# A change to a kernel

A Trainium2 kernel in Tile. Each change is traced through the code before it is run; then its result is given, and at the end why.

## The inputs

From the reference program:

~~~python
D_MODEL = 1024
BATCH = 1
SEQ = 256
DEPTH = 2
N_MIXERS = 2
N_A_LAYERS = (DEPTH + 1) // 2
N_B_LAYERS = DEPTH // 2
EPS = 1e-6
D_FF = ((8 * D_MODEL // 3 + 127) // 128) * 128
A_DK = 128
A_DV = 128
A_HEADS = D_MODEL // A_DK
A_CONV = 4
A_CHUNK = 64
B_HD = 64
B_HEADS = D_MODEL // B_HD
B_KV_HEADS = 4
B_WINDOW = 128
B_BLOCK = 128
DEPTH_2 = 1
HEAD_DIM = 64
ATTN_Q_HEADS = D_MODEL // (2 * HEAD_DIM)
ATTN_KV_HEADS = ATTN_Q_HEADS // 4
ATTN_GROUP = ATTN_Q_HEADS // ATTN_KV_HEADS
ATTN_WIDTH = ATTN_Q_HEADS * HEAD_DIM
KV_WIDTH = ATTN_KV_HEADS * HEAD_DIM
WINDOW = 128
BLOCK = 128
ROPE_THETA = 500000.0
ROT_DIM = HEAD_DIM // 4
RWKV_HEADS = D_MODEL // (2 * HEAD_DIM)
RWKV_WIDTH = RWKV_HEADS * HEAD_DIM
DECAY_RANK = 64
ICLR_RANK = 64
GATE_RANK = 128
N_BRANCH = 2
D_FF_2 = 4 * D_MODEL
PLE_DIM = 256
NORM_EPS = 1e-6
GN_EPS = 64e-5
O_Q = 0
O_K = O_Q + ATTN_WIDTH
O_V = O_K + KV_WIDTH
O_RWKV = O_V + KV_WIDTH
O_GATE = O_RWKV + RWKV_COLS
_drawn_inputs = setup_inputs
def setup_inputs(seed=0):
    out = dict(first_inputs(seed))
    for name, value in second_inputs(seed + 1).items():
        if name != "x":
            out[name + "_2"] = value
    return out
def setup_inputs(seed=0):
    import zlib
    import numpy as np
    out = dict(_drawn_inputs(seed))
    spreads = {}
    factors = {'ffn1_norm': 3.741,
     'ffn2_norm': 4.946,
     'a_out_norm': 4.998,
     'b_sinks': 8.577,
     'q_norm_2': 8.0,
     'k_norm_2': 8.0,
     'sink_2': 8.0,
     'w2_2': 4.435,
     'k_k_2': 4.038,
     'k_a_2': 3.266,
     'lnx_w_2': 3.857,
     'lnx_b_2': 8.0,
     'norm_ple_2': 26.328,
     'b_b_in': 6.519,
     'b_b_out': 6.877}
    for name, (base, spread) in spreads.items():
        noise = np.random.default_rng([zlib.crc32(name.encode()), seed]).standard_normal(out[name].shape)
        drawn = base * np.exp(spread * noise) if base else spread * noise
        out[name] = __import__('jax').numpy.asarray(drawn.astype(out[name].dtype))
    for name, factor in factors.items():
        out[name] = (out[name] * factor).astype(out[name].dtype)
    return out
~~~

## The kernel

This version passes the check below. Parts that the changes do not touch are left out, as marked.

~~~python
from contextlib import ExitStack
from itertools import chain as chained
import numpy as np
import concourse.bass as bass
import concourse.tile as tile
from concourse import mybir
F32 = mybir.dt.float32
F32R = mybir.dt.float32r
AF = mybir.ActivationFunctionType
ALU = mybir.AluOpType
PSUM = bass.MemoryType.PSUM
P = 128
D = 1024
KT = D // P
NFF = 22
EPS = 1e-6
NEG = -1e30
VEC_COLS = {}
def _vec_layout():
    at = 0
    for name, n in (
        ("ffn1_0", 8), ("ffn1_1", 8), ("mix_0", 8), ("mix_1", 8), ("ffn2_0", 8), ("ffn2_1", 8),
        ("norm_mix", 8), ("norm_ffn", 8), ("norm_ple", 8), ("conv", 96), ("b_qk", 10),
        ("mu", 14), ("a0", 8), ("k_k", 4), ("k_a", 4), ("r_k", 8), ("final", 8),
        ("lnx_w", 4), ("lnx_b", 4), ("out_norm", 1),
    ):
        VEC_COLS[name] = (at, n)
        at += n
    return at
VEC_N = _vec_layout()
ROW_COLS = {}
def _row_layout():
    at = 0
    for name, n in (
        ("final", 1024), ("b_out", 1024), ("b_v", 256), ("dt", 8), ("A_log", 8),
        ("sinks_b", 16), ("sink_2", 8), ("w0", 1024),
        ("qk_norm", 128),
    ):
        ROW_COLS[name] = (at, n)
        at += n
    return at
ROW_N = _row_layout()
def _consts():
# ... lines 44 to 62 left out
    for d in range(2):
        m = np.zeros((P, 2, P), np.float32)
        for step in range(2):
# ... lines 66 to 70 left out
            m[:, step] = np.where(direct[None, :], at[:, None] <= at[None, :], at[:, None] < at[None, :])
        rw.append((f"m{d}", m.reshape(P, 2 * P)))
    groups["scan"] = rw
    half = 8
# ... lines 75 to 81 left out
        at = 0
# ... lines 83 to 87 left out
CONSTS, CONST_COLS = _consts()
def program(tc, a, out, stages=None):
    with ExitStack() as ctx:
        _program(ctx, tc, a, out, stages)
def _program(ctx, tc, a, out, stages):
    nc = tc.nc
    def on(name):
        return stages is None or name in stages
    cpool = ctx.enter_context(tc.tile_pool(name="const", bufs=1))
    wpool = ctx.enter_context(tc.tile_pool(name="weights", bufs=1))
    hpool = ctx.enter_context(tc.tile_pool(name="acts", bufs=1))
    psA = ctx.enter_context(tc.tile_pool(name="psA", bufs=4, space=PSUM))
    psB = ctx.enter_context(tc.tile_pool(name="psB", bufs=4, space=PSUM))
    def bank(pool=None):
        pool = pool or psB
        return pool.tile([P, 512], F32, tag="A" if pool is psA else "B", name="bank")
    x = [[cpool.tile([P, 512], F32, tag=f"x{h}{n}", name=f"x{h}{n}") for n in range(2)] for h in range(2)]
# ... lines 105 to 107 left out
    cst = {}
    def consts(pool, group):
        v = a["c_" + group]
        cst[group] = pool.tile(list(v.shape), F32, tag="c_" + group, name="c_" + group)
        nc.sync.dma_start(cst[group], v)
    consts(cpool, "base")
    vec = cpool.tile([P, VEC_N], F32, tag="vec", name="vec")
    nc.sync.dma_start(vec, a["vec"])
    def C(name):
        g, o, n = CONST_COLS[name]
        return cst[g][:, o:o + n]
    def V(name):
        o, n = VEC_COLS[name]
        return vec[:, o:o + n]
    def load_row(pool, name, tag=None):
        o, n = ROW_COLS[name]
        t = pool.tile([P, n], F32, tag=tag or "row_" + name, name="row_" + name)
        nc.sync.dma_start(t, a["rows"][0, o:o + n].partition_broadcast(P))
        return t
    ident, ones = C("ident"), C("ones")
    mhalf = cpool.tile([P, 16], F32, tag="mhalf", name="mhalf")
    nc.vector.memset(mhalf, -0.5)
    def weights(ap, pool=None, pieces=1):
        n = ap.shape[-1]
        raw = wpool.tile([P, n], F32, tag="raw", bufs=3, name="raw")
        nc.sync.dma_start(raw, ap)
        hi, lo = ((pool or wpool).tile([P, n], F32R, tag=t, bufs=5, name=t) for t in ("wh", "wl"))
        for i in range(pieces):
            c = slice(i * n // pieces, (i + 1) * n // pieces)
            nc.scalar.copy(hi[:, c], raw[:, c])
            nc.vector.tensor_tensor(lo[:, c], raw[:, c], hi.bitcast(F32)[:, c], ALU.subtract)
        return hi, lo
    def mm3(o, l, r, start, stop, **kw):
        nc.tensor.matmul(o, l[0], r[0], start=start, stop=False, **kw)
        nc.tensor.matmul(o, l[0], r[1], start=False, stop=False, **kw)
        nc.tensor.matmul(o, l[1], r[0], start=False, stop=stop, **kw)
    def mm(o, lhsT, rhs, start=True, stop=True, **kw):
        nc.tensor.matmul(o, lhsT, rhs, start=start, stop=stop, **kw)
    def rsqrt(o, in_, n):
        nc.gpsimd.tensor_tensor(o, in_, mhalf[:, :n], ALU.pow)
    def rsqrt_dve(o, in_, n):
        y, h, q = (hpool.tile([P, n], F32, tag=f"rsq{j}", bufs=2, name="rsq") for j in range(3))
        I32 = mybir.dt.int32
        nc.vector.tensor_scalar(y.bitcast(I32), in_.bitcast(I32), -0.5, 1597463007.0, ALU.mult, ALU.add)
        nc.vector.tensor_scalar(h, in_, -0.5, None, ALU.mult)
        for j in range(3):
            nc.vector.tensor_tensor(q, y, y, ALU.mult)
            nc.vector.tensor_tensor(q, q, h, ALU.mult)
            nc.vector.scalar_tensor_tensor(o if j == 2 else y, q, 1.5, y, ALU.add, ALU.mult)
    def split_act(src, n, tag="aT", bufs=3, scale=None, pool=None):
        hi, lo = ((pool or hpool).tile([P, n], F32R, tag=tag + t, bufs=bufs, name=tag) for t in "hl")
        if scale is None:
            nc.scalar.copy(hi, src)
            nc.vector.tensor_tensor(lo, src, hi.bitcast(F32), ALU.subtract)
        else:
            nc.scalar.activation(hi, src, AF.Copy, scale=scale)
            nc.vector.scalar_tensor_tensor(lo, src, scale, hi.bitcast(F32), ALU.mult, ALU.subtract)
        return hi, lo
    class norm_T:
        def __init__(self, wn):
            self.wn, self.t = wn, []
            self._half()
            close()
        def __len__(self):
            return KT
        def __getitem__(self, k):
            if k >= 3 and len(self.t) < KT:
                self._half()
            return self.t[k]
        def _half(self):
            for _ in range(KT // 4):
                ps, k0 = bank(), len(self.t)
                for q in range(2):
                    n, c = divmod(k0 + q, 4)
                    for h in range(2):
                        nc.tensor.transpose(ps[:, q * 256 + h * P:q * 256 + (h + 1) * P], x[h][n][:, c * P:(c + 1) * P], ident)
                for q in range(2):
                    hi = hpool.tile([P, 256], F32R, tag="hTh", bufs=8, name="hTh")
                    lo = hpool.tile([P, 256], F32R, tag="hTl", bufs=8, name="hTl")
                    src, w = ps[:, q * 256:(q + 1) * 256], self.wn[:, k0 + q:k0 + q + 1]
                    nc.scalar.activation(hi, src, AF.Copy, scale=w)
                    nc.vector.scalar_tensor_tensor(lo, src, w, hi.bitcast(F32), ALU.mult, ALU.subtract)
                    self.t.append((hi, lo))
    def norm_stats():
        st = hpool.tile([P, 8], F32, tag="nstat", bufs=2, name="nstat")
        for n in range(2):
            for h in range(2):
                junk = hpool.tile([P, 512], F32, tag="junk", bufs=1, name="junk")
                nc.scalar.activation(junk, x[h][n], AF.Square, accum_out=st[:, n * 2 + h:n * 2 + h + 1])
        nc.vector.tensor_tensor(st[:, 4:6], st[:, 0:2], st[:, 2:4], ALU.add)
        nc.vector.tensor_scalar(st[:, 4:6], st[:, 4:6], 1.0 / D, EPS, ALU.mult, ALU.add)
        rstd = hpool.tile([P, 2], F32, tag="rstd", bufs=2, name="rstd")
        rsqrt(rstd, st[:, 4:6], 2)
        return rstd
    def across(rstd):
        ps = bank()
        for h in range(2):
            dg = hpool.tile([P, P], F32, tag="dg", bufs=2, name="dg")
            nc.vector.tensor_scalar(dg, ident, rstd[:, h:h + 1], None, ALU.mult)
            mm(ps[:, h * P:(h + 1) * P], ones, dg)
        rb = hpool.tile([P, 256], F32, tag="rb", bufs=1, name="rb")
        nc.scalar.copy(rb, ps[:, :256])
        return rb
    def token_steps(hT, blocks, n, accs):
        per = 1024 // n
        for i, ap in enumerate(blocks):
            w = weights(ap)
            for q in range(per):
                k = per * i + q
                for h in range(2):
                    mm3(accs[h][:, :n], [t[:, h * P:(h + 1) * P] for t in hT[k]],
                        [t[:, q * n:(q + 1) * n] for t in w], k == 0, k == len(hT) - 1)
                    yield 3 * n / 2400, 0
    def token_major(hT, blocks, n, pool=None):
        accs = [bank(pool or psA) for _ in range(2)]
        for _ in token_steps(hT, blocks, n, accs):
            pass
        return accs
    def channel_steps(hT, ap, ps):
        w = weights(ap)
        for k in range(KT):
            mm3(ps, [t[:, k * P:(k + 1) * P] for t in w], hT[k], k == 0, k == KT - 1)
            yield 0.32, 0
    def channel_major(hT, ap, pool=None):
        ps = bank(pool)[:, :256]
        for _ in channel_steps(hT, ap, ps):
            pass
        return ps
    def weave(chains, fill=(), share=0.0, ahead=200, slack=1.0):
        fill = iter(fill)
        now, owed, left = 0.0, 0.0, [[0.0, i, c] for i, c in enumerate(chains)]
        while left:
            e = min(left, key=lambda e: e[:2])
# ... lines 241 to 258 left out
    class Residual:
        def __init__(self, total, scale=None, hold=3):
            self.acc = None
            self.total, self.scale, self.hold = total, scale, hold
            self.i, self.held = 0, []
        def _mms(self, i, aT, w, n):
            for h in range(2):
                mm3(self.acc[h][n], [t[:, h * P:(h + 1) * P] for t in aT],
                    [t[:, n * 512:(n + 1) * 512] for t in w], i == 0, i == self.total - 1)
        def add(self, aT, w):
            i = self.i
            self.i += 1
            if self.acc is None:
                self.acc = [[bank(psA) for _ in range(2)] for _ in range(2)]
            if i < self.total - self.hold:
                for n in range(2):
                    self._mms(i, aT, w, n)
                return
            self.held.append((i, aT, w))
            if self.i == self.total:
                self._half(0)
                opened.append(self)
        def _half(self, n):
            for e in self.held:
                self._mms(*e, n)
            for h in range(2):
                if self.scale is None:
                    nc.vector.tensor_tensor(x[h][n], self.acc[h][n], x[h][n], ALU.add)
                else:
                    sc = self.scale if isinstance(self.scale, float) else self.scale[:, h:h + 1]
                    nc.vector.scalar_tensor_tensor(x[h][n], self.acc[h][n], sc, x[h][n], ALU.mult, ALU.add)
    opened = []
    def close():
        while opened:
            opened.pop()._half(1)
    def ffn(w, wn, own, hold=4, at=2):
        hT = norm_T(wn)
        rb = None
        half = hpool.tile([P, 2], F32, tag="half", bufs=2, name="half")
        res = Residual(NFF, half, hold)
        pend = None
        for j in range(NFF):
            g, u, d = (weights(w[j, :, i * 1024:(i + 1) * 1024], own if i == 2 and j >= at else None, 2) for i in range(3))
            ps = bank()
            for k in range(KT):
                for i, t in enumerate((g, u)):
                    mm3(ps[:, i * 256:(i + 1) * 256], [z[:, k * P:(k + 1) * P] for z in t], hT[k],
                        k == 0 and i == 0, k == KT - 1, skip_group_check=True)
            if rb is None:
                rstd = norm_stats()
                nc.vector.tensor_scalar(half, rstd, 0.5, None, ALU.mult)
                rb = across(rstd)
            gs = hpool.tile([P, 256], F32, tag="gs", bufs=2, name="gs")
            nc.vector.tensor_tensor(gs, ps[:, 0:256], rb, ALU.mult)
            nc.scalar.activation(gs, gs, AF.Silu)
            av = hpool.tile([P, 256], F32, tag="av", bufs=2, name="av")
            nc.vector.tensor_tensor(av, ps[:, 256:512], gs, ALU.mult)
            if pend:
                res.add(*pend)
            pend = (split_act(av, 256, bufs=hold + 1, pool=own), d)
        res.add(*pend)
    q32 = [slice(32 * r, 32 * r + 32) for r in range(4)]
    def inverse_scratch(tl, nu):
        un = tl([nu, 136], "iun")
        nc.vector.tensor_copy(un, C("unit").unsqueeze(1).to_broadcast([P, nu, 136]))
        return un
    def tri_inverse(tl, Lc, off, nu, sign, unit, X, ydst=None):
        W = nu * 32
        uv = lambda y: y.rearrange("p (u s) -> p u s", u=nu)
        uf = lambda y: y.rearrange("p u s -> p (u s)")
        halves = lambda y: y.rearrange("p u (a s) -> p u a s", a=2)
        grid = lambda m: C(m).unsqueeze(1).unsqueeze(3).to_broadcast([P, nu, 2, 16])
        op = ALU.subtract if sign > 0 else ALU.add
        Lm, Ld = tl([nu, 32], "iLm"), tl([nu, 16], "iLd")
        nc.vector.tensor_tensor(halves(Lm), halves(Lc), grid("nhalf" if sign > 0 else "half"), ALU.mult)
        nc.vector.tensor_tensor(Ld, Lm[:, :, 0:16], Lm[:, :, 16:32], ALU.add)
        Yc = tl([nu, 16], "iYc")
        for k in range(16):
            o = k * (k + 1) // 2
            if k:
                row = tl([nu, 16], "irow", 3)[:, :, 0:k]
                nc.vector.stream_shuffle(row, Ld[:, :, 0:k], [i // 16 * 16 + k for i in range(32)])
                nc.vector.tensor_tensor(unit[:, :, o:o + k], row, Yc[:, :, 0:k], ALU.mult)
            nc.vector.tensor_reduce(Yc[:, :, k], unit[:, :, o:o + k + 1], mybir.AxisListType.X, ALU.add)
        Y, Xt = tl([nu, 32], "iY"), tl([nu, 32], "iX")
        nc.vector.tensor_tensor(halves(Y), Yc.unsqueeze(2).to_broadcast([P, nu, 2, 16]), grid("half"), ALU.mult)
        nc.vector.transpose(uf(Xt), uf(Y))
        yield 0, 14.0
        ps = bank()
        for u in range(nu):
            for r in q32:
                mm(ps[r, u * 32:u * 32 + 32], Lc[r, u], Y[r, u])
        T = tl([nu, 32], "iT")
        nc.vector.tensor_tensor(T, uv(ps[:, :W]), C("lev4").unsqueeze(1).to_broadcast([P, nu, 32]), ALU.mult)
        yield 0.15 * nu, 1.6
        ps = bank()
# ... lines 355 to 364 left out
        T = tl([nu, 32], "iT")
        ps = bank()
# ... lines 367 to 369 left out
        for l in low:
            nc.scalar.copy(T[l], uv(ps[l, :W]))
        for i, r in enumerate(q32):
            c = slice(i % 2 * 32, i % 2 * 32 + 32)
            nc.scalar.copy(X[r, :, c], Xt[r])
            if ydst:
                nc.scalar.copy(ydst(r)[:, :, c], Y[r])
        yield 0.08 * nu, 1.6
        ps = bank()
# ... lines 379 to 388 left out
    def deltanet():
        H, HG, HEAD_LAG = 8, 4, 9.5
        GATES_AT = (8,)
        SC = P ** -0.5
        hT = norm_T(V("mix_0"))
        with tc.tile_pool(name="delta", bufs=1) as dp:
            def tl(shape, tag, bufs=1, dt=F32):
                return dp.tile([P] + list(shape), dt, tag=tag, bufs=bufs, name=tag)
            def col(tag):
                return tl([2, H], "c_" + tag)
            def flat(t):
                return t.rearrange("p c h -> p (c h)")
# ... lines 401 to 403 left out
            dt, alog = (load_row(dp, n) for n in ("dt", "A_log"))
            wba = tl([KT * 16], "wba")
            nc.sync.dma_start(wba, a["a_w_ba"])
            consts(dp, "inv")
            wbah, wbal = tl([KT * 16], "wbah", dt=F32R), tl([KT * 16], "wbal", dt=F32R)
            nc.scalar.copy(wbah, wba)
            nc.vector.tensor_tensor(wbal, wba, wbah.bitcast(F32), ALU.subtract)
            beta, e, g, z, G, eG, kd, rq = (col(n) for n in ("beta", "e", "g", "z", "G", "eG", "kd", "rq"))
            tiles = [[tl([8, P], n, 2) for n in ("GA", "GL")] for gr in range(2)]
            rb = rstd = None
            decayed = []
            def setup():
                nonlocal rb, rstd
                pb = bank()
                for k in range(KT):
                    mm3(pb[:16, :256], [t[:, k * 16:(k + 1) * 16] for t in (wbah, wbal)], hT[k], k == 0, k == KT - 1)
                rstd = norm_stats()
                yield 2.6, 0
                if rb is None:
                    rb = across(rstd)
                baT = dp.tile([16, 256], F32, tag="baT", name="baT")
                nc.scalar.copy(baT, pb[:16, :256])
                yield 0.2, 0.8
                ps = bank()
                for c in range(2):
                    nc.tensor.transpose(ps[:, c * 16:(c + 1) * 16], baT[:, c * P:(c + 1) * P], ident[:16, :16])
                ba = tl([2, 16], "ba")
                for c in range(2):
# ... lines 432 to 449 left out
                yield 0.1, 3.0
                for gr, (GA, GL) in enumerate(tiles):
                    for c in range(2):
                        gt = tl([HG, P], ("S1", "qs")[c])
# ... lines 454 to 463 left out
                        yield 0.85, 2.0
                    decayed.append(gr)
            conv = V("conv").rearrange("p (t j) -> p t j", j=4)
            unit = inverse_scratch(tl, 8)
# ... lines 468 to 471 left out
            def project(h, i, dst):
                ps = bank(psA)[:, :256]
                nonlocal rb
                yield from channel_steps(hT, a["a_w_qkv"][h, i], ps)
                if rb is None:
                    rb = across(rstd)
                xp = tl([260], "xp", 2)
                nc.vector.memset(xp[:, 0:3], 0.0)
                nc.vector.tensor_tensor(xp[:, 3:259], ps, rb, ALU.mult)
                acc = tl([256], "cacc", 2)
                cw = conv[:, i * 8 + h]
# ... lines 483 to 488 left out
            groups = []
            for gr, (GA, GL) in enumerate(tiles):
                s = Group()
                groups.append(s)
                s.gr, s.A, s.L, s.K, s.Q, s.done = gr, GA, GL, [], [], [0, 0, 0]
                s.R = tl([8, P], "R", 2)
                s.kdt = tl([HG, P], "kdt", 2)
                s.b2e = tl([2, HG], "b2e", 2)
                s.rb = tl([2, HG], "rb", 2)
            def stream():
                late, t = [], 0.0
                def run(gen):
                    nonlocal t
                    for r in gen:
                        t += r[0]
                        yield r
                        while late and late[0][0] <= t and len(decayed) > late[0][2].gr:
                            f = late.pop(0)
                            f[1](*f[2:])
                            yield 0.8, 0
                todo = [(gr, i, hh) for gr, i in ((0, 1), (1, 1), (0, 2), (0, 0), (1, 2), (1, 0)) for hh in range(HG)]
                for n, (gr, i, hh) in enumerate(todo):
                    if n in GATES_AT:
                        yield from run(gates(GATES_AT.index(n)))
                    s, h = groups[gr], HG * gr + hh
                    dst = tl([2, P], "qkv"[i], (5, 8, 3)[i])
                    yield from run(project(h, i, dst))
                    late.append((t + HEAD_LAG, (queries, keys, values)[i], s, hh, h, dst))
                for n in range(2):
                    if zs[n] is None:
                        yield from run(gates(n))
                yield from outputs(0)
            def norms(y, pt, at):
                sq = tl([2, P], "sq", 2)
                nc.scalar.activation(sq, y, AF.Square)
                for c in range(2):
                    mm(pt[:, at + c:at + c + 1], sq[:, c], ones[:, 0:1])
                r = tl([2], "rn", 3)
                nc.vector.tensor_scalar(r, pt[:, at:at + 2], EPS, None, ALU.add)
                rsqrt(r, r, 2)
                return r
            def keys(s, hh, h, K):
                s.K.append(K)
                pt = bank()
                for c in range(2):
                    mm(pt[:, c * P:(c + 1) * P], K[:, c], K[:, c])
                nc.tensor.transpose(pt[:, 256:384], K[:, 0], ident)
                rk = norms(K, pt, 384)
                nc.vector.tensor_tensor(s.rb[:, :, hh], rk, beta[:, :, h], ALU.mult)
                b2 = tl([2], "b2", 2)
                nc.vector.tensor_tensor(b2, s.rb[:, :, hh], rk, ALU.mult)
                for c in range(2):
                    nc.vector.scalar_tensor_tensor(s.L[:, HG * c + hh], pt[:, c * P:(c + 1) * P], b2[:, c:c + 1],
# ... lines 542 to 545 left out
            def values(s, hh, h, vT):
                pt = bank()
                for c in range(2):
                    nc.tensor.transpose(pt[:, c * P:(c + 1) * P], vT[:, c], ident)
                for c in range(2):
                    nc.scalar.activation(s.R[:, HG * c + hh], pt[:, c * P:(c + 1) * P], AF.Copy, scale=s.rb[:, c, hh:hh + 1])
                s.done[2] += 1
            def queries(s, hh, h, Q):
                s.Q.append(Q)
                pt = bank()
                for c in range(2):
                    mm(pt[:, c * P:(c + 1) * P], s.K[hh][:, c], Q[:, c])
                r = norms(Q, pt, 256)
                nc.vector.tensor_scalar(rq[:, :, h], r, SC, None, ALU.mult)
                hv = s.A.rearrange("p (c e) s -> p c e s", c=2)[:, :, hh]
                nc.vector.tensor_tensor(hv, v3(pt[:, :256]), hv, ALU.mult)
                s.done[0] += 1
            def until(s, i):
                while s.done[i] < HG:
                    yield 0, 0.5
            def scales(s, c):
                ssq, m4 = tl([HG], "ssq", 2), tl([HG], "m4", 2)
                for h in range(HG):
                    junk = tl([P], "junk2")
                    nc.scalar.activation(junk, s.O[:, HG * c + h], AF.Square, accum_out=ssq[:, h:h + 1])
                rqp = rq[:, c, HG * s.gr:HG * s.gr + HG]
                nc.vector.tensor_tensor(m4, rqp, rqp, ALU.mult)
                nc.vector.tensor_tensor(m4, m4, ssq, ALU.mult)
                nc.vector.tensor_scalar(m4, m4, 1.0 / P, EPS, ALU.mult, ALU.add)
                rsqrt(m4, m4, HG)
                nc.vector.tensor_tensor(s.cs4[:, c], m4, rqp, ALU.mult)
            def chain(s):
# ... lines 578 to 580 left out
                for r in q32:
                    nc.scalar.copy(Lc[r], L4[r, :, r])
                X, Y = X64[gr], Yf[gr]
                lo, hi = slice(0, 64), slice(64, P)
                yield from tri_inverse(tl, Lc, lambda u, h, l: L4[h, u, l], 8, 1, unit, X,
                                       lambda r: Y[r, :, (lo if r.start < 64 else hi)])
                ps = bank()
                for u in range(8):
                    mm(ps[lo, u * 64:u * 64 + 64], L4[hi, u, lo], Y[hi, u, hi])
                T = tl([8, 64], "T128")
                nc.scalar.copy(T[lo], ps[lo].rearrange("p (u s) -> p u s", u=8))
                yield 0.9, 1.6
                ps = bank()
# ... lines 594 to 597 left out
                U = tl([8, P], "U")
# ... lines 599 to 601 left out
                def four(ps, l, r):
                    for h in range(HG):
                        mm(ps[:, hs[h]], l(h), r(h))
                    return vu(ps)
# ... lines 606 to 630 left out
            def gates(n):
                accs = [bank(psA) for _ in range(2)]
                yield from token_steps(hT, [a["a_w_z"][n, i] for i in range(4)], 512, accs)
                zs[n] = tl([2, HG, P], f"zs{n}")
                for h in range(2):
                    nc.scalar.activation(zs[n][:, h], vu(accs[h]), AF.Silu, scale=rstd[:, h:h + 1])
# ... lines 637 to 659 left out
    def sliding_window():
        hT = norm_T(V("mix_1"))
        with tc.tile_pool(name="swa", bufs=1) as sp:
            def tl(shape, tag, bufs=1, dt=F32):
                return sp.tile([P] + list(shape), dt, tag=tag, bufs=bufs, name=tag)
# ... lines 665 to 670 left out
            def project(t, dst):
                nonlocal rb, rstd
                ps = channel_major(hT, a["b_w_qk"][t], psA)
                if rb is None:
                    rstd = norm_stats()
                    rb = across(rstd)
                    for n in range(2):
                        for h in range(2):
                            nc.gpsimd.tensor_tensor(x[h][n], x[h][n], bo[:, n * 512:(n + 1) * 512], ALU.add)
                tmp = tl([256], "ptmp", 2)
                nc.vector.tensor_tensor(tmp, ps, rb, ALU.mult)
                nc.scalar.activation(dst, tmp, AF.Identity, bias=bqk[:, t:t + 1])
# ... lines 683 to 705 left out
            def turn(i, g, e, pr):
                pt = bank()
                for w in range(3):
                    nc.tensor.transpose(pt[:, w * P:(w + 1) * P], pr[:, w * P:(w + 1) * P], ident)
                prT = tl([384], "prT", 3)
                nc.vector.tensor_copy(prT, pt[:, :384])
                return i, g, e, prT
# ... lines 713 to 738 left out
            def advance(n1, n2):
                while len(q2) > n2:
                    values(*q2.pop(0))
                while len(q1) > n1:
                    q2.append(turn(*q1.pop(0)))
# ... lines 744 to 761 left out
    def sub_pool(name):
        pool = tc.tile_pool(name=name, bufs=1)
        class Sub:
            def __enter__(self):
                self.pool = pool.__enter__()
                return self
            def __exit__(self, *e):
                return pool.__exit__(*e)
            def __call__(self, shape, tag, bufs=1, dt=F32):
                return self.pool.tile([P] + list(shape), dt, tag=tag, bufs=bufs, name=tag)
        return Sub()
    def second_mixer():
        wc = hpool.tile([P, 8], F32, tag="wc", bufs=1, name="wc")
        nc.vector.tensor_tensor(wc, V("final"), V("norm_mix"), ALU.mult)
        fin = wpool.tile([P, D], F32, tag="raw", bufs=3, name="fin")
        nc.sync.dma_start(fin, a["rows"][0, 0:D].partition_broadcast(P))
        st = hpool.tile([P, 2, 2, 2], F32, tag="fstat", bufs=1, name="fstat")
        rs = hpool.tile([P, 4], F32, tag="rstd2", bufs=1, name="rstd2")
        r1, rstd = rs[:, 0:2], rs[:, 2:4]
        hT = norm_T(wc)
        def sums():
            for n in range(2):
                for h in range(2):
                    junk = hpool.tile([P, 512], F32, tag="junk", bufs=1, name="junk")
                    nc.scalar.activation(junk, x[h][n], AF.Square, accum_out=st[:, 0, n, h:h + 1])
            for n in range(2):
                for h in range(2):
                    nc.vector.tensor_tensor(x[h][n], x[h][n], fin[:, n * 512:(n + 1) * 512], ALU.mult)
                    junk = hpool.tile([P, 512], F32, tag="junk", bufs=1, name="junk")
                    nc.scalar.activation(junk, x[h][n], AF.Square, accum_out=st[:, 1, n, h:h + 1])
            ss = hpool.tile([P, 2, 2], F32, tag="fss", bufs=1, name="fss")
# ... lines 793 to 797 left out
        def finish_norm():
            for n in range(2):
                for h in range(2):
                    nc.scalar.activation(x[h][n], x[h][n], AF.Copy, scale=r1[:, h:h + 1])
# ... lines 802 to 808 left out
    omm = cpool.tile([P, 14], F32, tag="omm", name="omm")
    hmu = cpool.tile([P, 14], F32, tag="hmu", name="hmu")
    nc.vector.tensor_scalar(omm, V("mu"), -1.0, 1.0, ALU.mult, ALU.add)
    nc.vector.tensor_scalar(hmu, V("mu"), 0.5, None, ALU.mult)
    def mixer2_body(tl, hT, rstd, sums, finish_norm):
        NT = 4
        EH = float(np.exp(-0.5) / 2)
        sh = lambda tag, bufs: hpool.tile([P, 256], F32, tag=tag, bufs=bufs, name=tag)
# ... lines 817 to 841 left out
        def shifted(t, dst):
            ps = bank(psA)[:, :256]
            yield from channel_steps(hT, a["w_rwkv"][t], ps)
            if state["rb"] is None:
                state["rb"] = across(rstd)
            zp = tl([258], "zp", 2)
            nc.vector.memset(zp[:, 0:258:257], 0.0)
            nc.vector.tensor_tensor(zp[:, 1:257], ps, state["rb"], ALU.mult)
            zm, zn = sh("gs", 2), sh("av", 2)
            nc.scalar.activation(zm, zp[:, 1:257], AF.Copy, scale=omm[:, t:t + 1])
            nc.vector.tensor_tensor(zn, zp[:, 0:256], zp[:, 2:258], ALU.add)
            nc.vector.scalar_tensor_tensor(dst, zn, hmu[:, t:t + 1], zm, ALU.mult, ALU.add)
        def p_wa():
            wa = tl([256], "wa")
            yield from shifted(12, wa)
            nc.scalar.activation(wa[0:64], wa[0:64], AF.Tanh)
            state["wa"] = wa
        def p_gl():
            gl = tl([256], "gl")
            yield from shifted(13, gl)
            nc.scalar.activation(gl, gl, AF.Tanh, scale=0.5)
            nc.vector.tensor_scalar(gl, gl, 0.5, 0.5, ALU.mult, ALU.add)
            state["gl"] = gl
        def p_rkv(t, name):
            y = tl([256], "p_" + name, 2 if name != "v" else 1)
            yield from shifted(4 * "rkv".index(name) + t, y)
            state[name][t] = y
        outer, inner = slice(0, 4, 3), slice(1, 3)
        def rw_chain(t):
# ... lines 871 to 911 left out
            for d in range(2):
# ... lines 913 to 937 left out
                if d == 0:
                    BK = tl([2, 2, 4, 64], "BK")
                    AR = tl([1024], "qk")[:, 0:1024].rearrange("p (d m w s) -> p d m w s", d=2, m=2, w=4) if t == 2 else \
# ... lines 941 to 968 left out
            def chunk(M, d, i):
                c = i if d == 0 else 3 - i
                return flat(M[:, d, c // 2, 2 * (c % 2):2 * (c % 2) + 2])
# ... lines 972 to 1003 left out
            X = X64[t % 2]
            py = bank(psA)
            mm(py[:, 0:256], zero[:, 0:P], zero)
            S = tl([2, P], "S", 2)
            nc.gpsimd.memset(S, 0.0)
            hs = [slice(0, 64), slice(64, P)]
            for i in range(4):
# ... lines 1011 to 1014 left out
                UV = [tl([P], "UV", 4) for _ in range(2)]
# ... lines 1016 to 1021 left out
                if i > 0:
                    for d in range(2):
                        mm(pr[q[d], 0:P], chunk(AR, d, i)[:, q[d]], S[:, d], False, True, skip_group_check=True)
                R = tl([P], "R", 2)
                nc.scalar.copy(R, pr[:, 0:P])
                if i > 0:
                    for d in range(2):
                        mm(py[p[d], cs[d] // 2 * P:(cs[d] // 2 + 1) * P], chunk(AR, d, i)[:, p[d]], S[:, d], False, True,
                           skip_group_check=True)
                yield 0.6, 1.2
                pu = bank()
                for e in range(2):
                    for h in hs:
                        mm(pu[h, hs[e]], X[h, e * 4 + i], R[h, hs[e]])
                nc.vector.tensor_copy(UV[0][q[0]], pu[q[0], 0:P])
                nc.scalar.copy(UV[1][q[1]], pu[q[1], 0:P])
                yield 0.3, 1.2
                if i < 3:
                    pS = bank()
                    for e in range(2):
                        if i > 0:
                            mm(pS[hs[e], 0:P], ident[:, hs[e]], S[:, :, hs[e]], True, False, skip_group_check=True)
                        for d in range(2):
                            mm(pS[hs[e], d * 64:(d + 1) * 64], bkt[d][:, i, hs[e]], UV[d][:, hs[e]], i == 0, True,
                               skip_group_check=True)
                    for e in range(2):
                        nc.vector.tensor_tensor(S[hs[e], :, hs[e]], v2(pS[hs[e], 0:P]),
                                                sf[hs[e], i].unsqueeze(2).to_broadcast([64, 2, 64]), ALU.mult)
                for e in range(2):
                    for d in range(2):
                        mm(py[p[d], cs[d] // 2 * P + e * 64:cs[d] // 2 * P + e * 64 + 64], M[d][:, e, i, p[d]],
                           UV[d][:, hs[e]], False, True, skip_group_check=True)
                yield 0.9, 1.0
            state["rw"][t] = 2
# ... lines 1056 to 1075 left out
            yield 0, 3.5
            ps, pg = bank(), bank()
            for j, y in enumerate((bv, yn)):
                for m in range(2):
                    nc.tensor.transpose(ps[:, (2 * j + m) * P:(2 * j + m + 1) * P], y[:, m * P:(m + 1) * P], ident)
            mm(pg[:, 0:256], g2, state["gl"])
            o = sh("aTh", 3)
            nc.scalar.activation(o, ps[:, 256:512], AF.Identity, scale=V("lnx_w")[:, t:t + 1], bias=V("lnx_b")[:, t:t + 1])
            nc.vector.tensor_tensor(o, o, ps[:, 0:256], ALU.add)
            nc.vector.tensor_tensor(o, o, pg[:, 0:256], ALU.mult)
            sT[t] = split2(o)
            state["rw"][t] = 3
            yield 0.9, 0
        def split2(src):
            hi, lo = tl([256], "sTh", 4, F32R), tl([256], "sTl", 4, F32R)
            nc.scalar.copy(hi, src)
            nc.vector.tensor_tensor(lo, src, hi.bitcast(F32), ALU.subtract)
            return hi, lo
        qkv = {}
        def p_q():
            qkv["q"] = [bank(psA) for _ in range(2)]
            yield from token_steps(hT, [a["w_q"][0, i] for i in range(4)], 512, qkv["q"])
        def p_kv():
            qkv["kv"] = [bank(psA) for _ in range(2)]
            yield from token_steps(hT, [a["w_kv"][i] for i in range(2)], 256, qkv["kv"])
        sTa = []
        def gqa_chain():
# ... lines 1103 to 1112 left out
            for m in range(2):
# ... lines 1114 to 1118 left out
                nc.scalar.activation(v, qkv["kv"][m][:, 128:256], AF.Copy, scale=rs)
                vs.append(v)
                ss = tl([10], "qss", 2)
                for at, n in ((0, 8), (8, 2)):
                    sq = hpool.tile([P, 512], F32, tag="junk", bufs=1, name="junk")[:, :n * 64]
# ... lines 1124 to 1143 left out
                for t in range(4):
                    nc.tensor.transpose(ps[:, t * P:(t + 1) * P], qk[:, t * P:(t + 1) * P], ident)
                qt = big()
                nc.scalar.copy(qt, ps)
                qT.append(qt)
                ps = bank()
                nc.tensor.transpose(ps[:, 0:P], qk[:, 512:640], ident)
                nc.scalar.copy(kT[:, m * P:(m + 1) * P], ps[:, 0:P])
                yield 0.5, 0.5
            q1, q2 = [], []
# ... lines 1154 to 1167 left out
            def turn(m, hd, e, pr):
                ps = bank()
                for c in range(2):
                    nc.tensor.transpose(ps[:, c * P:(c + 1) * P], pr[:, c * P:(c + 1) * P], ident)
                prT = tl([256], "sTl", 4)
                nc.scalar.copy(prT, ps[:, 0:256])
                return m, hd, e, prT
            po, outs = {}, []
            def values(m, hd, e, prT):
# ... lines 1177 to 1180 left out
                if hd == 7:
# ... lines 1182 to 1188 left out
                    nc.vector.tensor_tensor(hx(o), hx(po[m]), den.unsqueeze(2).to_broadcast([P, 8, 64]), ALU.mult)
                    outs.append(o)
            todo = [(m, t, e) for m in range(2) for t in range(4) for e in range(2)]
            while todo or q1 or q2:
                if q2:
                    values(*q2.pop(0))
                if q1:
                    q2.append(turn(*q1.pop(0)))
                if todo:
                    q1.append(scores(*todo.pop(0)))
                yield 0.9, 1.2
            yield 0, 1.5
            for k in range(4):
                ps = bank()
                for m in range(2):
                    nc.tensor.transpose(ps[:, m * P:(m + 1) * P], outs[m][:, k * P:(k + 1) * P], ident)
                sTa.append(split2(ps[:, 0:256]))
                yield 0.2, 0.5
            state["gqa"] = True
        def block_steps(src, blocks, ps):
            for i, ap in enumerate(blocks):
                w = weights(ap)
                for q in range(4):
                    k = 4 * i + q
                    for h in range(2):
                        for j, (l, r) in enumerate(((0, 0), (0, 1), (1, 0))):
                            mm(ps[:, h * 256:(h + 1) * 256], src[k][l][:, h * P:(h + 1) * P], w[r][:, q * 256:(q + 1) * 256],
                               k == 0 and h == 0 and j == 0, k == len(src) - 1 and j == 2, skip_group_check=True)
                    yield 0.64, 0
        mg, gts = {}, {}
        def p_gate(br, nb, pool=psA, g=None):
            ps = bank(pool)
            for i, r in enumerate(block_steps(hT, [a["w_gate"][br * 4 + nb, i] for i in range(2)], ps)):
                yield r
                if (br, nb, i) == (0, 0, 4):
                    sums()
                    nc.vector.tensor_scalar(hrstd, rstd, 0.5, None, ALU.mult)
            if g is None:
                g = tl([512], "gt", 6)
            for h in range(2):
                nc.scalar.activation(g[:, h * 256:(h + 1) * 256], ps[:, h * 256:(h + 1) * 256], AF.Tanh, scale=hrstd[:, h:h + 1])
            gts[br, nb] = g
        def p_up(br, nb, pool=psA):
            ps = bank(pool)
            src = sTa if br == 0 else [sT[t] for t in range(NT)]
            yield from block_steps(src, [a["w_up_rwkv" if br else "w_up_attn"][nb]], ps)
            g = gts[br, nb]
            nc.vector.scalar_tensor_tensor(g, g, 1.0, ps, ALU.add, ALU.mult)
            if br == 0:
                mg[nb] = g
            else:
                nc.vector.tensor_tensor(mg[nb], mg[nb], g, ALU.add)
        def flag(gen, name):
            yield from gen
            state[name] = True
        state["kv"] = False
        attn_done = lambda: state["gqa"]
        merged = lambda: len(mg) == 4
# ... lines 1247 to 1254 left out
        def late_gate(nb):
            if not spare:
                spare.append(tl([1024], "qk"))
            return p_gate(1, nb, g=spare[0][:, (nb - 2) * 512:(nb - 1) * 512])
        tasks += [(lambda: merged() and state["rw"][2] > 1, lambda nb=nb: late_gate(nb)) for nb in (2, 3)]
        def stream():
            while tasks:
                j = next((j for j, (ok, _) in enumerate(tasks) if ok is None or ok()), None)
                if j is None:
                    yield 0.5, 0
                    continue
                yield from tasks.pop(j)[1]()
                state["up0"] = merged()
        weave([rw_chain(t) for t in range(NT)] + [gqa_chain()], stream(), share=0.25, ahead=150, slack=0.95)
        finish_norm()
        res = Residual(KT, 0.5)
        def out_tile(k):
            ps = bank()
            for h in range(2):
                at = h * 256 + k % 2 * P
                nc.tensor.transpose(ps[:, h * P:(h + 1) * P], mg[k // 2][:, at:at + P], ident)
            return split_act(ps[:, :256], 256), weights(a["w_out"][k])
        pend, k = [], 0
        for nb in range(4):
            if (1, nb) not in gts:
                for _ in p_gate(1, nb, psB):
                    pass
            for _ in p_up(1, nb, psB):
                pass
            while k < (2 * nb if nb < 3 else KT):
                if len(pend) > 1:
                    res.add(*pend.pop(0))
                pend.append(out_tile(k))
                k += 1
        for e in pend:
            res.add(*e)
    def ffn_relu2(own, hold=4):
        hT = norm_T(V("norm_ffn"))
        sq = hpool.tile([P, 2], F32, tag="half", bufs=2, name="half")
        res = Residual(32, sq, hold)
        pend = None
        for j in range(32):
            ps = channel_major(hT, a["w_ff1"][j])
            d = weights(a["w_ff2"][j], own if j > 1 else None)
            if j == 0:
                rstd = norm_stats()
                nc.vector.tensor_tensor(sq, rstd, rstd, ALU.mult)
            r = hpool.tile([P, 256], F32, tag="gs", bufs=2, name="gs")
            nc.scalar.activation(r, ps, AF.Relu)
            av = hpool.tile([P, 256], F32, tag="av", bufs=2, name="av")
            nc.vector.tensor_tensor(av, ps, r, ALU.mult)
            if pend:
                res.add(*pend)
            pend = (split_act(av, 256, bufs=hold + 1, pool=own), d)
        res.add(*pend)
    def ple_input(sp):
        pT = sp.tile([P, 512], F32, tag="pT", name="pT")
        nc.sync.dma_start(pT, a["pT"])
        return [split_act(pT[:, k * 256:(k + 1) * 256], 256, bufs=2, pool=sp) for k in range(2)]
    def ple(sp, pT):
        pw = {}
        def project(n):
            acc = token_major(pT, [a["w_ple"][n]], 512)
            for h in range(2):
                t = pw[h, n] = sp.tile([P, 512], F32, tag="pw", bufs=4, name="pw")
                nc.vector.tensor_copy(t, acc[h])
        project(0)
        hT = norm_T(V("norm_ple"))
        project(1)
        rstd = None
        for n in range(2):
            ws = [weights(a["w_ple_gate"][n, i]) for i in range(4)]
            accs = [bank(psA) for _ in range(2)]
            steps = [(k, h) for k in range(KT) for h in range(2)] if n == 0 else [(k, h) for h in range(2) for k in range(KT)]
            for k, h in steps:
                mm3(accs[h], [t[:, h * P:(h + 1) * P] for t in hT[k]],
                    [t[:, k % 2 * 512:(k % 2 + 1) * 512] for t in ws[k // 2]], k == 0, k == KT - 1)
            rstd = norm_stats() if rstd is None else rstd
            for h in range(2):
                for c in (slice(0, 256), slice(256, 512)):
                    g = sp.tile([P, 256], F32, tag="pg", bufs=4, name="pg")
                    nc.scalar.activation(g, accs[h][:, c], AF.Sigmoid, scale=rstd[:, h:h + 1])
                    nc.vector.tensor_tensor(g, g, pw[h, n][:, c], ALU.mult)
                    nc.vector.tensor_tensor(g, g, x[h][n][:, c], ALU.add)
                    nc.sync.dma_start(out[h * P:(h + 1) * P, n * 512 + c.start:n * 512 + c.stop], g)
    ring = lambda: tc.tile_pool(name="ffn", bufs=1)
    if on("f1_0"):
# ... lines 1342 to 1357 left out
    with tc.tile_pool(name="ple", bufs=1) as sp:
# ... lines 1359 to 1370 left out
def pack(inputs):
    A = {k: np.asarray(v) for k, v in inputs.items()}
    o = {"x": A["x"][0], **CONSTS}
    def tiles(w, n):
        K, N = w.shape
        return w.reshape(K // P, P, N // n, n).transpose(2, 0, 1, 3)
    def pieces(w, n, per):
        t = tiles(w, n)
        B, KK = t.shape[:2]
        return t.reshape(B, KK // per, per, P, n).transpose(0, 1, 3, 2, 4).reshape(B, KK // per, P, per * n)
    def glu(gu, down):
        g = np.stack([pieces(w, P, KT)[:, 0] for w in (gu[:, :NFF * P], gu[:, NFF * P:])], axis=2)
        return np.concatenate([g.reshape(NFF, P, 2 * D), down.reshape(NFF, P, D)], axis=2)
    for f in ("ffn1", "ffn2"):
        o[f + "_w"] = np.stack([glu(A[f + "_w_gu"][l], A[f + "_w_down"][l]) for l in range(2)])
    w = A["a_w_in"][0]
    o["a_w_qkv"] = pieces(w[:, :3072], P, KT)[:, 0].reshape(3, 8, P, D).transpose(1, 0, 2, 3)
    o["a_w_z"] = pieces(w[:, 3072:4096], 512, 2)
    o["a_w_ba"] = pieces(w[:, 4096:], 16, KT)[0, 0]
    o["a_w_out"] = A["a_w_out"][0].reshape(KT, P, D)
    w, b = A["b_w_in"][0], A["b_b_in"][0]
    order = [np.arange(64) + 64 * hd for i in range(2) for g in range(4) for hd in (8 * i + g, 8 * i + 4 + g)]
    qk = np.concatenate(order + [np.arange(1024, 1280)])
    o["b_w_qk"] = pieces(w[:, qk], P, KT)[:, 0]
    o["b_w_v"] = pieces(w[:, 1280:], 256, 4)[0]
    o["b_w_out"] = A["b_w_out"][0].reshape(KT, P, D)
    B = {k[:-2]: v for k, v in A.items() if k.endswith("_2")}
    w = B["w_in"][0]
    q2 = np.concatenate([np.arange(64) + 64 * hd for t in range(4) for hd in (t, 4 + t)])
    o["w_q"] = pieces(w[:, q2], 512, 2)
    o["w_kv"] = pieces(w[:, 512:768], 256, 4)[0]
    o["w_rwkv"] = pieces(w[:, 768:2560], P, KT)[:, 0]
    o["w_gate"] = pieces(w[:, 2560:], 256, 4)
    by_tile = lambda y: y.reshape(2, 64, 4, P).transpose(2, 1, 0, 3).reshape(4, 64, 256)
# ... lines 1405 to 1407 left out
    o["w_up_rwkv"] = pieces(B["w_up_rwkv"][0], 256, 4)[:, 0]
    o["w_out"] = B["w_out"][0].reshape(KT, P, D)
    o["w_ff1"] = pieces(B["w_ff1"][0], P, KT)[:, 0]
    o["w_ff2"] = B["w_ff2"][0].reshape(32, P, D)
    o["w_ple_gate"] = pieces(B["w_ple_gate"][0], 512, 2)
# ... lines 1413 to 1415 left out
    def put(name, v):
        at, n = VEC_COLS[name]
        vec[:, at:at + n] = v
    def cols(v):
        return v.reshape(-1, P).T
# ... lines 1421 to 1432 left out
    def putr(name, v):
        at, n = ROW_COLS[name]
        row[0, at:at + n] = v.reshape(-1)
# ... lines 1436 to 1446 left out
def kernel(**inputs):
    import concourse.bacc as bacc
    from concourse.bass_utils import run_bass_kernel_spmd
    nc = bacc.Bacc("TRN2", target_bir_lowering=False, num_devices=1)
    arrays, aps = {}, {}
    for name, v in pack(inputs).items():
        arrays[f"in_{name}_dram"] = v
        aps[name] = nc.dram_tensor(f"in_{name}_dram", v.shape, mybir.dt.from_np(v.dtype), kind="ExternalInput").ap()
    out = nc.dram_tensor("out_0_dram", (256, D), F32, kind="ExternalOutput").ap()
# ... lines 1456 to 1460 left out
~~~

## The check

Each version is built for the chip and then run in the instruction-level simulator with its race detector on. The run must end, and the outputs must be finite and agree with the reference within bounds. A version can fail by a data race, a semaphore race, a deadlock, NaN or inf, wrong values, a read of memory that it has not written, or a refusal by the build. The simulator fills memory that was never written with NaN and refuses most reads of bytes that still belong to an earlier tile. Tile gives a tile its slot at its first write; tiles of one tag take their slots in the order in which the code first writes them, while other ready work may be reordered; a deadlock over slots is found when the kernel is built. The race detector takes semaphore waits and drains, with what follows from them, as order. Queue order serves between TensorE's matmuls and transposes, except in the row-tile case below; on another engine it does not order a compute instruction's write after an earlier compute instruction's read, whatever the distance. It also counts as data races, when nothing orders them, two engines on one PSUM bank and 32-partition quadrant, reads included; two matmuls from different row tiles of one tiling mode into one bank and quadrant; and two Pool instructions in which different Q7 cores both read or both write the same 16 partitions, the cores being counted from each operand's start partition. A wait on an engine's compute instruction covers its earlier compute instructions. Most reads of SBUF or PSUM bytes last written under another tensor's name are refused, padding included.

## Change 1, to the kernel above

~~~diff
--- before.py
+++ after.py
@@ -141,6 +141,12 @@
         nc.tensor.matmul(o, l[0], r[0], start=start, stop=False, **kw)
         nc.tensor.matmul(o, l[0], r[1], start=False, stop=False, **kw)
         nc.tensor.matmul(o, l[1], r[0], start=False, stop=stop, **kw)
+    def mm2(o, l, both, start, stop):
+        nc.tensor.matmul(o, l[0], both, start=start, stop=False, skip_group_check=True)
+        nc.tensor.matmul(o[:, 0:256], l[1], both[:, 0:256], start=False, stop=stop, skip_group_check=True)
+    def fold(t, o):
+        nc.scalar.copy(t, o[:, 256:512])
+        nc.vector.tensor_tensor(t, t, o[:, 0:256], ALU.add)
     def mm(o, lhsT, rhs, start=True, stop=True, **kw):
         nc.tensor.matmul(o, lhsT, rhs, start=start, stop=stop, **kw)
     def rsqrt(o, in_, n):
@@ -165,7 +171,7 @@
         return hi, lo
     class norm_T:
         def __init__(self, wn):
-            self.wn, self.t = wn, []
+            self.wn, self.t, self.both = wn, [], []
             self._half()
             close()
         def __len__(self):
@@ -174,6 +180,9 @@
             if k >= 3 and len(self.t) < KT:
                 self._half()
             return self.t[k]
+        def pair(self, k):
+            self[k]
+            return self.both[k]
         def _half(self):
             for _ in range(KT // 4):
                 ps, k0 = bank(), len(self.t)
@@ -182,8 +191,9 @@
                     for h in range(2):
                         nc.tensor.transpose(ps[:, q * 256 + h * P:q * 256 + (h + 1) * P], x[h][n][:, c * P:(c + 1) * P], ident)
                 for q in range(2):
-                    hi = hpool.tile([P, 256], F32R, tag="hTh", bufs=8, name="hTh")
-                    lo = hpool.tile([P, 256], F32R, tag="hTl", bufs=8, name="hTl")
+                    both = hpool.tile([P, 512], F32R, tag="hT", bufs=8, name="hT")
+                    hi, lo = both[:, 0:256], both[:, 256:512]
+                    self.both.append(both)
                     src, w = ps[:, q * 256:(q + 1) * 256], self.wn[:, k0 + q:k0 + q + 1]
                     nc.scalar.activation(hi, src, AF.Copy, scale=w)
                     nc.vector.scalar_tensor_tensor(lo, src, w, hi.bitcast(F32), ALU.mult, ALU.subtract)
@@ -299,20 +309,21 @@
         pend = None
         for j in range(NFF):
             g, u, d = (weights(w[j, :, i * 1024:(i + 1) * 1024], own if i == 2 and j >= at else None, 2) for i in range(3))
-            ps = bank()
-            for k in range(KT):
-                for i, t in enumerate((g, u)):
-                    mm3(ps[:, i * 256:(i + 1) * 256], [z[:, k * P:(k + 1) * P] for z in t], hT[k],
-                        k == 0 and i == 0, k == KT - 1, skip_group_check=True)
+            pg, pu = bank(), bank()
+            for t, o in ((g, pg), (u, pu)):
+                for k in range(KT):
+                    mm2(o, [z[:, k * P:(k + 1) * P] for z in t], hT.pair(k), k == 0, k == KT - 1)
             if rb is None:
                 rstd = norm_stats()
                 nc.vector.tensor_scalar(half, rstd, 0.5, None, ALU.mult)
                 rb = across(rstd)
             gs = hpool.tile([P, 256], F32, tag="gs", bufs=2, name="gs")
-            nc.vector.tensor_tensor(gs, ps[:, 0:256], rb, ALU.mult)
+            fold(gs, pg)
+            nc.vector.tensor_tensor(gs, gs, rb, ALU.mult)
             nc.scalar.activation(gs, gs, AF.Silu)
             av = hpool.tile([P, 256], F32, tag="av", bufs=2, name="av")
-            nc.vector.tensor_tensor(av, ps[:, 256:512], gs, ALU.mult)
+            fold(av, pu)
+            nc.vector.tensor_tensor(av, av, gs, ALU.mult)
             if pend:
                 res.add(*pend)
             pend = (split_act(av, 256, bufs=hold + 1, pool=own), d)
@@ -1294,15 +1305,18 @@
         res = Residual(32, sq, hold)
         pend = None
         for j in range(32):
-            ps = channel_major(hT, a["w_ff1"][j])
+            ps, w = bank(), weights(a["w_ff1"][j])
+            for k in range(KT):
+                mm2(ps, [t[:, k * P:(k + 1) * P] for t in w], hT.pair(k), k == 0, k == KT - 1)
+            av = hpool.tile([P, 256], F32, tag="av", bufs=2, name="av")
+            fold(av, ps)
             d = weights(a["w_ff2"][j], own if j > 1 else None)
             if j == 0:
                 rstd = norm_stats()
                 nc.vector.tensor_tensor(sq, rstd, rstd, ALU.mult)
             r = hpool.tile([P, 256], F32, tag="gs", bufs=2, name="gs")
-            nc.scalar.activation(r, ps, AF.Relu)
-            av = hpool.tile([P, 256], F32, tag="av", bufs=2, name="av")
-            nc.vector.tensor_tensor(av, ps, r, ALU.mult)
+            nc.scalar.activation(r, av, AF.Relu)
+            nc.vector.tensor_tensor(av, av, r, ALU.mult)
             if pend:
                 res.add(*pend)
             pend = (split_act(av, 256, bufs=hold + 1, pool=own), d)
~~~

### Trace

1. The hunks in order.
 - Hunk 1 adds `mm2`: a 512-wide matmul plus a 256-wide matmul into one bank. It also adds `fold`: an ACT copy of `o[:, 256:512]` into SBUF, then a DVE add of `o[:, 0:256]`.
 - Hunk 2 adds the list `self.both` to `norm_T`.
 - Hunk 3 adds `pair(k)`.
 - Hunk 4 replaces tags `hTh` and `hTl` ([P,256], 8 bufs each) by tag `hT` ([P,512], 8 bufs), with `hi` and `lo` as slices.
 - Hunk 5 gives `ffn` two psB banks `pg` and `pu` per trip instead of one, runs the g matmuls before the u matmuls, and folds into `gs` and `av`.
 - Hunk 6 makes `ffn_relu2` use `mm2` on one bank and fold into `av`, with `av` first written before the `d` weights.

2. Arithmetic of `mm2`. The old `mm3` summed l0·r0, l0·r1 and l1·r0. The new first matmul puts l0·hi in columns 0..255 and l0·lo in columns 256..511. The second adds l1·hi to columns 0..255. `fold` sums the two halves, giving the same three terms. The stationary slice is [128,128] and the moving operand is `both`, [128,512], so the output is [128,512] fp32 = 2048 bytes, exactly one bank. The Trainium skill's TensorE page allows a moving operand of 512 for all dtypes. `token_steps` with n=512 already streams F32R at that width.

3. Do the written bits give the right sums? At k=0, `start=True` on the 512-wide matmul clears the bank in all four quadrants, overwrites, and sets all 512 columns. The next matmul, `o[:, 0:256]` with `start=False`, finds set bits and adds. At k=1..7 both add. At k=7 the 256-wide matmul carries `stop`. No second start touches the bank, because `g` and `u` have their own banks `pg` and `pu`. The old shared-bank arrangement is gone.

4. Columns 256..511 never see `stop=True`, since the 512-wide matmul always passes `stop=False`. Does the read in `fold` then meet an open group? Both matmuls pass `skip_group_check=True`, and the Trainium skill's PSUM page says `last_mm` has no observable effect and that a synchronised read of a partial sum is allowed. Data at that point are complete: eight l0·lo terms. What remains is only a group check that the skip flag might not cover.

5. Index trace of `pair`. The constructor calls `_half` once: `KT // 4 = 2` passes of 2 tiles, so `t` and `both` each have 4 entries. In `ffn` j=0, `pair(0..2)` return existing entries. `pair(3)` evaluates `self[3]`, where k>=3 and len 4 < 8, so `_half` runs and both lists reach 8. `pair(7)` returns `both[7]`. During u and later trips the length is 8 and nothing runs. `both` is appended in the same loop body as `t`, so the indices agree.

6. Who writes `both` before it is read? `nc.scalar.activation(hi, ...)` writes columns 0..255, and the DVE `scalar_tensor_tensor(lo, ...)` writes 256..511, all under one tile name. Both outputs are F32R, so the 512-wide matmul reads only bytes produced in that dtype. The DVE op has one PSUM tensor (`src`), a pointer scalar `w`, and `hi.bitcast(F32)` in SBUF. `hi` is now a slice, so bitcast applies to a slice of equal element size; `rsqrt_dve` writes the same form with `in_.bitcast`. Shape stays [128,256]. Other consumers (`channel_steps`, `token_steps`, `block_steps`, `ple`) slice `hT[k]` entries further, as `t[:, h * P:(h + 1) * P]`, which stays within 256 columns.

7. Space: the old tags took 2·8·1024 = 16384 bytes per partition, and the new one takes 8·2048 = 16384. There is no growth. Whether an omitted line allocates under the old tag names cannot be told.

8. PSUM slots in `ffn`, j=0. First writes of tag B in code order: two banks of the constructor's `_half`, `pg` (k=0), two banks of the second `_half` (at k=3, while `pg` is open), `pu`, then the bank of `across`. Is there a cycle at the last one? Live at that time are `pg` and `pu`. The two `_half` banks are released by the activations and DVE ops on `hT` tiles, which wait for nothing later; the g matmuls from k=4 themselves need those results. So two of four slots are free for `across`. Slots come from a free pool. Even if `across` had to take `pg`'s slot, `fold(gs, pg)` does not need `rb`, so the data would hold no cycle, though the ACT order would then have to change.

9. Middle trip, j=5: `pg` and `pu` need two slots, trip 4's two are released by `fold(gs, pg)` and `fold(av, pu)`. Those need `gs` and `av` slots (2 bufs), whose trip-3 users are the Silu/multiply and `split_act`, neither waiting on trip 5's PE work. After j=21 the last `res.add(*pend)` runs the n=0 half of the held group in psA, whose 4 banks are separate from psB. The next `norm_T` constructor takes psB banks, then `close()` frees psA. No chain returns to its start.

10. `weights` rings, 5 bufs. j=0 writes g0,u0,d0 in wpool, j=1 writes g1,u1,d1. d1 is the sixth and needs g0, which was consumed by j=0's first eight steps. d0 is consumed by `res.add` in trip 1, after g1 and u1. g2 needs u0's slot and u2 needs d0's or g1's, all with earlier PE users. Finishing g before u releases g sooner and changes no order of first writes.

11. `fold` as machine steps. ACT copy reads `pg[:, 256:512]` and writes `gs`; the DVE add reads `gs` and `pg[:, 0:256]`, writing `gs`. One PSUM input only, SBUF fp32 output. Could ACT and DVE hit one bank at once? The DVE add depends on the ACT result in `gs`, so a semaphore separates them. PE writing `pu` meanwhile is in another bank. Reuse of `pg`'s bank waits on both readers through Tile's release.

12. Values afterwards: `gs = raw_g * rb`, Silu, then `av = raw_u * gs`, with u's own factor left to `half` as before. The in-place ops are same-index elementwise.

13. `ffn_relu2`, j=0: `bank()` is psB, as `channel_major(hT, ap)` with pool None was. At k=3 two `_half` banks join one open bank, total 3 of 4. `av` is raw; `r = relu(av)`, `av = av * r`, scale `sq = rstd²` follows in `Residual`. The DVE multiply into `av` waits for ACT's read of `av`, because its input `r` comes from that instruction. `split_act` then reads `av`. Trip 2's `av` waits only for trip 0's split. With w0,d0,w1,d1,w2 in wpool, five slots fit.

14. Weighing: no fault was established. The riskiest new access is the read of `o[:, 256:512]` without a closing `stop`, covered by `skip_group_check=True` on the matmul in `mm2`. The next is the seven-bank sequence at j=0, covered by the release of the `_half` banks before `across`. The forecast is that the check is met.

Verdict before the run: it passes the check (chance of passing: 86 in 100).

### Result

The version passed the check.

## Why change 1 passed

A near version was refused by the build:

~~~text
AssertionError: tensor_tensor: in0 and in1 cannot both be in PSUM; an instruction reads at most one non-scalar input from PSUM (copy one to SBUF first)
  line 91, in program: _program(ctx, tc, a, out, stages)
  line 1356, in _program: ffn(a["ffn1_w"][0], V("ffn1_0"), own)
  line 320, in ffn: fold(gs, pg)
  line 148, in fold: nc.vector.tensor_tensor(t, o[:, 0:256], o[:, 256:512], ALU.add)
~~~

From that version to this one:

~~~diff
--- before.py
+++ after.py
@@ -146,5 +146,6 @@
         nc.tensor.matmul(o[:, 0:256], l[1], both[:, 0:256], start=False, stop=stop, skip_group_check=True)
     def fold(t, o):
-        nc.vector.tensor_tensor(t, o[:, 0:256], o[:, 256:512], ALU.add)
+        nc.scalar.copy(t, o[:, 256:512])
+        nc.vector.tensor_tensor(t, t, o[:, 0:256], ALU.add)
     def mm(o, lhsT, rhs, start=True, stop=True, **kw):
         nc.tensor.matmul(o, lhsT, rhs, start=start, stop=stop, **kw)
~~~

The easiest place to break was `fold`. `mm2` leaves the two partial sums in two halves of one PSUM bank, columns 0 to 255 and 256 to 511, and they must be added. The near version did so in one instruction, `nc.vector.tensor_tensor(t, o[:, 0:256], o[:, 256:512], ALU.add)`, and the build refused it: in0 and in1 "cannot both be in PSUM". The rule comes from the message. The Trainium skill's PSUM page states it too, and says that on the chip the second PSUM input is read as zeros with no error.

This version first runs `nc.scalar.copy(t, o[:, 256:512])`, so that half reaches SBUF. Then `nc.vector.tensor_tensor(t, t, o[:, 0:256], ALU.add)` has one PSUM input. The add reads `t`, which the copy writes, so it waits for ScalarE and the two engines do not read the bank together.

The sums are right because each bank gets one start. In `mm2` the 512-wide matmul at k=0 clears and writes all 512 columns, and every later matmul adds. `pg` and `pu` are separate banks, so neither start clears the other's bits. The new `hT` tag takes 8·2048 = 16384 bytes per partition, the same as the two old tags.

The trace in hindsight. Step 11 decided it: "One PSUM input only", with the add ordered behind the copy through `gs`. Steps 2 and 3 close the arithmetic and the written bits.

Step 14 is loose in "the seven-bank sequence at j=0". Step 8's own list is two, `pg`, two, `pu` and one for `across`, which is seven only with the constructor's pair; those two are first written before trip 0, so five belong to j=0.

Step 10's counts stand: the down weights use `own` only for j >= 2, so d1 is the sixth in `wpool`, g2 the seventh and u2 the eighth. Slots come from a free pool, so u2 can take d0's or g1's, whichever is released first.

Step 9 is false in "trip-3 users": it speaks of the folds of trip 4, and with 2 bufs the `gs` and `av` of trip 4 follow those of trip 2. Likewise, with four psB banks and two per trip, `pg` and `pu` of trip 5 can take the banks of trip 3. The users it names are the same in every trip, so its conclusion stands.

Step 6 is false about `channel_steps`: it passes `hT[k]` whole to `mm3` as the moving operand and does not slice it further. This is harmless, since `hi` and `lo` are each [128,256], as before.

The pass settles step 4's doubt about the group check.

To carry over. When a change splits one sum over two column ranges of a PSUM bank, check that the instruction joining them takes at most one tensor input from PSUM, and that the ScalarE and VectorE reads of that bank are ordered, by data or by a wait.
